# A change to a kernel

A Trainium2 kernel in Tile. Each change is traced through the code before it is run; then its result is given, and at the end why.

## The inputs

From the reference program:

~~~python
D_MODEL = 1024
BATCH = 1
SEQ = 512
DEPTH = 1
N_META = 16
SSM_WIDTH = 1024
SSM_GROUP = 16
SSM_GROUPS = SSM_WIDTH // SSM_GROUP
SSM_STATE = 64
DT_MIN = 1e-3
DT_MAX = 1e-1
HGRN_WIDTH = 1024
HGRN_HEAD_DIM = 128
HGRN_HEADS = HGRN_WIDTH // HGRN_HEAD_DIM
HGRN_CHUNK = 16
D_FF = 2816
CONV_WIDTH = 3
EPS = 1e-6
IN_COLS = SSM_WIDTH + 4 * HGRN_WIDTH + 2 * D_MODEL
GRID_W = 64
N_MEM = 256
HEAD_DIM = 64
NA_HEADS = 6
NA_WIDTH = NA_HEADS * HEAD_DIM
NA_WIN_ROWS = 8
NA_WIN_COLS = 16
RW_HEADS = 6
RW_WIDTH = RW_HEADS * HEAD_DIM
DECAY_LORA = 64
AAA_LORA = 64
GATE_LORA = 128
MEM_HEADS = 4
MEM_WIDTH = MEM_HEADS * HEAD_DIM
N_BRANCH = 3
N_EXPERTS = 16
EC_CAPACITY = 2
EXPERT_FF = 2 * D_MODEL
RMS_EPS = 1e-6
GN_EPS = 64e-5
IN_WIDTHS = (NA_WIDTH, NA_WIDTH, NA_WIDTH, RW_WIDTH, RW_WIDTH, RW_WIDTH, DECAY_LORA, AAA_LORA, GATE_LORA, MEM_WIDTH, D_MODEL, D_MODEL, D_MODEL)
D_IN = sum(IN_WIDTHS)
_drawn_inputs = setup_inputs
def setup_inputs(seed=0):
    out = dict(first_inputs(seed))
    for name, value in second_inputs(seed + 1).items():
        if name != "x":
            out[name + "_2"] = value
    return out
def setup_inputs(seed=0):
    import zlib
    import numpy as np
    out = dict(_drawn_inputs(seed))
    spreads = {}
    factors = {'ssm_lambda_re': 64.0,
     'ssm_b_re': 3.042,
     'ssm_b_im': 3.367,
     'ssm_c_re': 3.165,
     'ssm_c_im': 3.294,
     'hgrn_norm_g': 4.797,
     'ffn_norm_g': 2.764,
     'conv_b': 4.631,
     'norm_mix_g_2': 3.333,
     'norm_mem_g_2': 8.0,
     'na_rpb_2': 32.689,
     'rw_mu_w_2': 25.702,
     'rw_w2_2': 2.913,
     'rw_a0_2': 3.421,
     'rw_k_k_2': 55.52,
     'rw_k_a_2': 5.349,
     'rw_ln_g_2': 44.136,
     'rw_ln_b_2': 58.128,
     'norm_ffn_g_2': 11.905,
     'norm_final_g_2': 7.766}
    for name, (base, spread) in spreads.items():
        noise = np.random.default_rng([zlib.crc32(name.encode()), seed]).standard_normal(out[name].shape)
        drawn = base * np.exp(spread * noise) if base else spread * noise
        out[name] = jnp.asarray(drawn.astype(out[name].dtype))
    for name, factor in factors.items():
        out[name] = (out[name] * factor).astype(out[name].dtype)
    return out
~~~

## The kernel

This version passes the check below. Parts that the changes do not touch are left out, as marked.

~~~python
import math
from contextlib import ExitStack
import numpy as np
import concourse.bass as bass
import concourse.tile as tile
from concourse import mybir
F32 = mybir.dt.float32
F32R = mybir.dt.float32r
BF16 = mybir.dt.bfloat16
I32 = mybir.dt.int32
AF = mybir.ActivationFunctionType
ALU = mybir.AluOpType
AX = mybir.AxisListType
PSUM = bass.MemoryType.PSUM
DRAM = bass.MemoryType.DRAM
D = 1024
L1 = 528
LT = 516
EPS = 1e-6
def bc(ap, shape):
    return ap.to_broadcast(shape)
TWO = {}
class _Phase:
    def __init__(self, k, name, acc, ps):
        self.k, self.name, self.na, self.np = k, name, acc, ps
    def __enter__(self):
        k, tc = self.k, self.k.tc
        self.g = ExitStack()
        k.tp = self.g.enter_context(tc.tile_pool(name="t" + self.name, bufs=1))
        k.acc = self.g.enter_context(tc.tile_pool(name="a" + self.name, bufs=self.na, space=PSUM))
        k.ps = self.g.enter_context(tc.tile_pool(name="p" + self.name, bufs=self.np, space=PSUM))
    def __exit__(self, *a):
        return self.g.__exit__(*a)
class Kern:
    def __init__(self, tc, ap, ctx):
        self.tc = tc
        self.nc = tc.nc
        self.ap = ap
        self.ctx = ctx
        self.n = 0
        self.big = ctx.enter_context(tc.tile_pool(name="big", bufs=1))
        self.wp = ctx.enter_context(tc.tile_pool(name="wp", bufs=1))
        self.dr = ctx.enter_context(tc.tile_pool(name="dr", bufs=1, space=DRAM))
    def phase(self, name, acc=2, ps=4):
        return _Phase(self, name, acc, ps)
    nt = ("hA", "hB", "hcum", "hqin", "hf", "hlf", "hsg")
    nw = 544
    def nm(self, s):
        self.n += 1
        return f"{s}_{self.n}"
    def B(self, shape, tag, dt=F32):
        return self.big.tile(shape, dt, tag=tag, name=self.nm(tag))
    def T(self, shape, tag, dt=F32, bufs=1):
        return self.tp.tile(shape, dt, tag=tag, name=self.nm(tag), bufs=max(bufs, TWO.get(tag, 1)))
    def PS(self, shape, tag="ps"):
        return self.ps.tile(shape, F32, tag=tag, name=self.nm(tag))
    def ACC(self):
        return self.acc.tile([128, 2, 512], F32, tag="acc", name=self.nm("acc"))
    def ACC1(self):
        return self.acc.tile([128, 512], F32, tag="acc1", name=self.nm("acc1"))
    def consts(self):
        nc = self.nc
        self.ident = self.B([128, 128], "ident")
        nc.sync.dma_start(self.ident, self.ap["ident"])
        self.ones = self.B([128, 128], "ones")
        nc.gpsimd.memset(self.ones, 1.0 / D)
        self.pv = self.B([128, PV_W], "pv")
        nc.sync.dma_start(self.pv, self.ap["pv"])
    def pvc(self, name, i=0, n=1):
        o = PV[name][0] + i
        return self.pv[:, o:o + n]
    def split(self, hi, lo, src, eng=None):
        nc = self.nc
        nc.scalar.copy(hi, src)
        nc.vector.tensor_tensor(lo, src, hi.bitcast(F32), ALU.subtract)
    def load_w(self, src, nk):
        nc = self.nc
        out = []
        sv = src.rearrange("(k p) m -> p k m", p=128)
        for a in range(0, nk, 4):
            n = min(4, nk - a)
            raw = self.wp.tile([128, 4, 128], F32, tag="wraw", name=self.nm("wraw"), bufs=4)
            nc.sync.dma_start(raw[:, :n], sv[:, a:a + n])
            hi = self.wp.tile([128, 4, 128], F32R, tag="whi", name=self.nm("whi"), bufs=3)
            nc.scalar.copy(hi[:, :n], raw[:, :n])
            lo = self.wp.tile([128, 4, 128], F32R, tag="wlo", name=self.nm("wlo"), bufs=3)
            nc.vector.tensor_tensor(lo[:, :n], raw[:, :n], hi[:, :n].bitcast(F32), ALU.subtract)
            out += [(hi[:, k], lo[:, k]) for k in range(n)]
        return out
    def mm3(self, out, w, z, nk, sl, k0=0, first=True, last=True):
        nc = self.nc
        zh, zl = z
        for k in range(nk):
            wh, wl = w[k]
            for i, (a, b) in enumerate(((wh, zh), (wh, zl), (wl, zh))):
                nc.tensor.matmul(
                    out, a, b[:, k0 + k, sl],
                    start=(first and k == 0 and i == 0),
                    stop=(last and k == nk - 1 and i == 2),
                )
    def dense(self, src, z, off=0, width=264):
        w = self.load_w(src, 8)
        acc = self.ACC()
        for n in range(2):
            self.mm3(acc[:, n, :width], w, z, 8, slice(off + n * width, off + (n + 1) * width))
        return acc[:, :, :width]
    def sumsq(self, srcs, n, w):
        nc = self.nc
        acc = self.ACC() if n == 2 else self.ACC1().unsqueeze(1)
        nk = len(srcs)
        for k, s in enumerate(srcs):
            sq = self.T([128, self.nw], self.nt[k % 2])
            nc.scalar.activation(sq[:, :n * w], s, AF.Square)
            for i in range(n):
                nc.tensor.matmul(acc[:, i, :w], self.ones, sq[:, i * w:(i + 1) * w], start=(k == 0), stop=(k == nk - 1))
        return acc[:, :, :w]
    def rsqrt(self, out, src, eps, tmp, t2):
        nc = self.nc
        v = self.nc.vector
        v.tensor_scalar(tmp, src, eps, None, ALU.add)
        nc.scalar.activation(out, tmp, AF.Ln)
        nc.scalar.activation(out, out, AF.Exp, scale=-0.5)
        v.tensor_tensor(t2, out, out, ALU.mult)
        v.tensor_tensor(t2, t2, tmp, ALU.mult)
        v.tensor_scalar(t2, t2, -0.5, 1.5, ALU.mult, ALU.add)
        v.tensor_tensor(out, out, t2, ALU.mult)
    def rsqrt_small(self, out, x, t):
        v = self.nc.vector
        ti = t.bitcast(I32)
        oi = out.bitcast(I32)
        v.tensor_scalar(ti, x.bitcast(I32), 1, None, ALU.logical_shift_right)
        v.tensor_scalar(oi, ti, -1, 0x5F3759DF, ALU.mult, ALU.add)
        for _ in range(3):
            v.tensor_tensor(t, out, out, ALU.mult)
            v.scalar_tensor_tensor(t, t, -0.5, x, ALU.mult, ALU.mult)
            v.scalar_tensor_tensor(out, t, 1.5, out, ALU.add, ALU.mult)
    def rstd(self, srcs, n, w):
        ms = self.sumsq(srcs, n, w)
        r = self.T([128, n, w], self.nt[4])
        tmp = self.T([128, n, w], self.nt[5])
        t2 = self.T([128, n, w], self.nt[6])
        self.rsqrt(r, ms, EPS, tmp, t2)
        return r.rearrange("p n w -> p (n w)")
    def norm_split(self, h, gname, off, n, w, hi, lo):
        nc = self.nc
        m = n * w
        srcs = [h[:, k, off:off + m] for k in range(8)]
        r = self.rstd(srcs, n, w)
        for k in range(8):
            z = self.T([128, self.nw], self.nt[2 + k % 2])
            nc.vector.scalar_tensor_tensor(z[:, :m], srcs[k], self.pvc(gname, k), r, ALU.mult, ALU.mult)
            self.split(hi[:, k, off:off + m], lo[:, k, off:off + m], z[:, :m])
    def norm_plain(self, h, gname, off, n, w, out):
        srcs = [h[:, k, off:off + n * w] for k in range(8)]
        r = self.rstd(srcs, n, w)
        for k in range(8):
            self.nc.vector.scalar_tensor_tensor(out[:, k], srcs[k], self.pvc(gname, k), r, ALU.mult, ALU.mult)
    def cmul(self, ore, oim, xr, xi, ar, ai, t1, t2, eng):
        e = eng
        e.tensor_tensor(t1, xr, ar, ALU.mult)
        e.tensor_tensor(t2, xi, ai, ALU.mult)
        e.tensor_tensor(ore, t1, t2, ALU.subtract)
        e.tensor_tensor(t1, xr, ai, ALU.mult)
        e.tensor_tensor(t2, xi, ar, ALU.mult)
        e.tensor_tensor(oim, t1, t2, ALU.add)
    def s5_params(self):
# ... lines 167 to 174 left out
        S = self.T([128, 24, 32], "s5s")
        ix = [0]
        def t():
            ix[0] += 1
            return S[:, ix[0] - 1]
# ... lines 180 to 184 left out
        MAGIC = 12582912.0
# ... lines 186 to 192 left out
        v.scalar_tensor_tensor(r, kk, -c3, r, ALU.mult, ALU.add)
        v.tensor_scalar(r, r, math.pi, -math.pi, ALU.min, ALU.max)
        sn, sh = t(), t()
        nc.scalar.activation(sn, r, AF.Sin)
        nc.scalar.activation(sh, r, AF.Sin, scale=0.5)
        self.a1 = (t(), t())
        ar, ai = self.a1
        v.tensor_tensor(sh, sh, sh, ALU.mult)
        v.tensor_scalar(sh, sh, -2.0, 1.0, ALU.mult, ALU.add)
        v.tensor_tensor(ar, mag, sh, ALU.mult)
        v.tensor_tensor(ai, mag, sn, ALU.mult)
        t1, t2 = t(), t()
        self.a2 = (t(), t())
        self.a4 = (t(), t())
        a8 = (t(), t())
        self.cmul(*self.a2, *self.a1, *self.a1, t1, t2, v)
        self.cmul(*self.a4, *self.a2, *self.a2, t1, t2, v)
        self.cmul(*a8, *self.a4, *self.a4, t1, t2, v)
        self.a8r = self.T([128, 2, 32], "a8r")
        self.a8i = self.T([128, 2, 32], "a8i")
# ... lines 213 to 230 left out
        self.coef = (cr, ci)
    def lag_table(self, o, x, a, ps_, conj, eng):
        e = eng
        Or, Oi = o
        xr, xi = x
        ar, ai = (bc(w[:, ps_].unsqueeze(2), [128, 8, 16]) for w in a)
        t1 = self.T([128, 8, 16], "ct1")
        t2 = self.T([128, 8, 16], "ct2")
        e.tensor_tensor(t1, xr, ar, ALU.mult)
        e.tensor_tensor(t2, xi, ai, ALU.mult)
        e.tensor_tensor(Or, t1, t2, ALU.add if conj else ALU.subtract)
        e.tensor_tensor(t1, xi, ar, ALU.mult)
        e.tensor_tensor(t2, xr, ai, ALU.mult)
        e.tensor_tensor(Oi, t1, t2, ALU.subtract if conj else ALU.add)
    def tabs(self):
        self.t5 = self.B([128, 2, 2048], "A5")
        t6 = self.B([128, 4096], "A6")
        self.Er = t6[:, 0:1024].rearrange("p (a t h) -> p a t h", a=8, t=8)
        self.Ei = t6[:, 1024:2048].rearrange("p (a t h) -> p a t h", a=8, t=8)
        self.x8 = t6[:, 2048:4096]
        self.cblk = self.x8.rearrange("p (r a h) -> p r a h", r=2, a=32)
        self.nc.sync.dma_start(self.cblk, self.ap["cblk"])
        self.nc.vector.tensor_scalar(self.cblk[:, 1], self.cblk[:, 1], -1.0, None, ALU.mult)
    def s5_states(self, qt):
        nc = self.nc
        v = nc.vector
        if qt == 0:
            self.G = self.T([128, 1024], "G")
            self.tabs()
        ps_ = slice(8 * qt, 8 * qt + 8)
        Er, Ei = self.Er, self.Ei
        self.lag_table((Er[:, :, 7], Ei[:, :, 7]), (self.sb[:, 0, ps_], self.sb[:, 1, ps_]), self.coef, ps_, False, v)
        for o, i, a in ((6, 7, self.a1), (5, 7, self.a2), (4, 6, self.a2), (3, 7, self.a4), (2, 6, self.a4), (1, 5, self.a4), (0, 4, self.a4)):
            self.lag_table((Er[:, :, o], Ei[:, :, o]), (Er[:, :, i], Ei[:, :, i]), a, ps_, False, v)
        ET = self.t5[:, qt % 2].rearrange("p (a r m) -> p a r m", a=8, r=2)
        for q in range(4):
            pt = self.PS([128, 4, 128])
            for i in range(4):
                pr = 2 * q + i // 2
                nc.tensor.transpose(pt[:, i], (Er, Ei)[i % 2][:, pr].rearrange("p t h -> p (t h)"), self.ident)
            nc.scalar.copy(ET[:, 2 * q:2 * q + 2].rearrange("p a r m -> p (a r) m"), pt)
        pg = self.PS([128, 8, 32])
        for pr in range(8):
            for ri in range(2):
                nc.tensor.matmul(
                    pg[:, pr], (Er, Ei)[ri][:, pr].rearrange("p t h -> p (t h)"),
                    self.cblk[:, ri, 8 * qt + pr], start=(ri == 0), stop=(ri == 1))
        nc.scalar.copy(self.G[:, 256 * qt:256 * qt + 256], pg.rearrange("p a b -> p (a b)"))
        if qt == 3:
            dd = Er.rearrange("p a t h -> p (a t h)")
            nc.sync.dma_start(dd[96:128], self.ap["sdd"])
            v.tensor_tensor(self.G[96:128], self.G[96:128], dd[96:128], ALU.add)
        return ET
    def s5_u(self, z):
        nc = self.nc
        ud = self.dr.tile([1024, 8, 66], F32, name="ud")
        for j in range(8):
            acc = self.dense(self.ap["w_in"][:, 128 * j:128 * j + 128], z)
            u = self.T([128, 8, 66], "u", bufs=1)
            for n in range(2):
                nc.scalar.copy(
                    u[:, :, 33 * n:33 * n + 33].rearrange("p t c -> p c t"),
                    acc[:, n].rearrange("p (c t) -> p c t", t=8))
            nc.scalar.dma_start(ud[128 * j:128 * j + 128], u)
        self.U8 = self.B([128, 64, 66], "A2")
        udv = ud.rearrange("(g h) t c -> t h g c", h=16)
        for t in range(8):
            (nc.scalar if t % 2 else nc.gpsimd).dma_start(self.U8[16 * t:16 * t + 16], udv[t])
    def s5_inputs(self, qt, ET):
        nc = self.nc
        if qt == 0:
            self.SV = self.B([128, 66, 2, 32], "A3")
            nc.vector.memset(self.SV[:, 0], 0.0)
        SV = self.SV
        for q in range(2 * qt, 2 * qt + 2):
            pt = self.ACC()
            for i in range(4):
                pr = 4 * q + i
                for ri in range(2):
                    for par in range(2):
                        nc.tensor.matmul(
                            pt[64 * par:64 * par + 64, ri, 66 * i:66 * i + 65],
                            ET[:, pr % 8, ri, 64 * par:64 * par + 64],
                            self.U8[:, 2 * pr + par, 0:65], start=True, stop=True)
            for ri in range(2):
                nc.scalar.copy(
                    SV[:, 1:66, ri, 4 * q:4 * q + 4].rearrange("p c a -> p a c"),
                    pt[:, ri, :264].rearrange("p (a c) -> p a c", c=66)[:, :, 0:65])
    def s5_scan(self):
        v = self.nc.vector
        SV = self.SV
        for c in range(65):
            t1 = self.T([128, 2, 32], "sct1", bufs=2)
            t2 = self.T([128, 2, 32], "sct2", bufs=2)
            v.tensor_tensor(t1, SV[:, c], self.a8r, ALU.mult)
            v.tensor_tensor(t2, SV[:, c, ::-1], self.a8i, ALU.mult)
            v.tensor_tensor(t1, t1, SV[:, c + 1], ALU.add)
            v.tensor_tensor(SV[:, c + 1], t1, t2, ALU.add)
    def s5_out(self, qt, y):
        nc = self.nc
        v = nc.vector
        g = nc.gpsimd
        ps_ = slice(8 * qt, 8 * qt + 8)
        if qt == 0:
            self.sc = self.T([128, 2, 32, 16], "sb")
            nc.sync.dma_start(self.sc, self.ap["sc"])
        Fr, Fi = self.Er, self.Ei
        cneg = self.T([128, 8, 16], "hjunk")
        g.tensor_scalar(cneg, self.sc[:, 1, ps_], -1.0, None, ALU.mult)
        self.lag_table((Fr[:, :, 0], Fi[:, :, 0]), (self.sc[:, 0, ps_], cneg), self.a1, ps_, True, g)
        for o, i, a in ((1, 0, self.a1), (2, 0, self.a2), (3, 1, self.a2), (4, 0, self.a4), (5, 1, self.a4), (6, 2, self.a4), (7, 3, self.a4)):
            self.lag_table((Fr[:, :, o], Fi[:, :, o]), (Fr[:, :, i], Fi[:, :, i]), a, ps_, True, g)
        Kt = self.t5[:, qt % 2].rearrange("p (t m) -> p t m", t=8)
        g.memset(Kt, 0.0)
        for t in range(8):
            (nc.scalar if t % 2 else nc.gpsimd).dma_start(
                Kt[0:16 * t + 16, t], self.G[112 - 16 * t:128, 256 * qt:256 * qt + 256])
        yt = self.x8[0:66].rearrange("p (t m) -> p t m", t=8)
        for q in range(2):
            pts = [self.PS([128, 4, 128]), self.PS([128, 4, 128])]
            for i in range(8):
                gl = 8 * q + i
                gg = 16 * qt + gl
                pr, par = gl // 2, gl % 2
                p0 = 64 * par
                o = pts[par][:66, i // 2]
                nc.tensor.matmul(o, self.U8[:, gg], Kt[:, :, 16 * gl:16 * gl + 16], start=True, stop=False)
                for ri in range(2):
                    nc.tensor.matmul(
                        o, self.SV[p0:p0 + 64, :, ri, gg // 2],
                        (Fr, Fi)[ri][p0:p0 + 64, pr].rearrange("p t h -> p (t h)"),
                        start=False, stop=(ri == 1))
            ytv = yt[:, :, 128 * q:128 * q + 128].rearrange("c t (g r h) -> c r g t h", r=2, h=16)
            for par in range(2):
                nc.scalar.copy(ytv[:, par], pts[par][:66].rearrange("c g (t h) -> c g t h", h=16))
        for jj in range(2):
            j = 2 * qt + jj
            for th in range(2):
                pt = self.PS([128, 4, 66])
                for t in range(4):
                    nc.tensor.transpose(pt[:, t], yt[:, 4 * th + t, 128 * jj:128 * jj + 128], self.ident[:66, :66])
                sq = self.T([128, 4, 66], "gsq", bufs=1)
                nc.scalar.activation(sq, pt, AF.Square)
                v.scalar_tensor_tensor(sq, sq, 1.0 / 0.044715, pt, ALU.add, ALU.mult)
                nc.scalar.activation(sq, sq, AF.Tanh, scale=0.044715 * math.sqrt(2.0 / math.pi))
                v.scalar_tensor_tensor(
                    y[:, j].rearrange("p (c t) -> p t c", t=8)[:, 4 * th:4 * th + 4],
                    sq, 1.0, pt, ALU.add, ALU.mult)
    def hgrn_prep(self):
        nc = self.nc
        v = nc.vector
        m = self.T([128, 8], "lbm")
        e0 = self.T([128, 8], "lbe0")
        e1 = self.T([128, 8], "lbe1")
        l0 = self.pvc("lb", 0, 8)
        l1 = self.pvc("lb", 8, 8)
        v.tensor_tensor(m, l0, l1, ALU.max)
        v.tensor_tensor(e0, l0, m, ALU.subtract)
        v.tensor_tensor(e1, l1, m, ALU.subtract)
        nc.scalar.activation(e0, e0, AF.Exp)
        nc.scalar.activation(e1, e1, AF.Exp)
        v.tensor_tensor(e1, e1, e0, ALU.add)
        v.reciprocal(e1, e1)
        lb = self.T([128, 8], "lbv")
        self.fmul = self.T([128, 8], "fmul")
        self.fadd = self.T([128, 8], "fadd")
        v.tensor_tensor(lb, e0, e1, ALU.mult)
        v.tensor_scalar(self.fmul, lb, -0.5, 0.5, ALU.mult, ALU.add)
        v.tensor_tensor(self.fadd, lb, self.fmul, ALU.add)
        self.hg2 = self.T([128, 1], "hg2")
        v.tensor_scalar(self.hg2, self.pvc("hgrn_g"), 2.0, None, ALU.mult)
        self.reset = self.T([128, 17, 32], "reset")
        nc.gpsimd.memset(self.reset, 1.0)
        nc.gpsimd.memset(self.reset[:, :, 0:1], 0.0)
        self.cmask = self.T([128, 32], "cmask", I32)
        nc.sync.dma_start(self.cmask, self.ap["cmask"])
        self.PT = []
        for i in range(2):
            pt = self.T([128, 5, 32], f"PT{i}")
            nc.gpsimd.memset(pt, 0.0)
            self.PT.append(pt)
        self.VX = []
        for i in range(2):
            vx = self.T([128, 2, 4, 128], f"VX{i}")
            nc.gpsimd.memset(vx, 0.0)
            self.VX.append(vx)
    def hgrn_alt(self):
        a = self.B([128, 4096], "A5")
        b = self.B([128, 4096], "A6")
        d = {}
        for x, tags in ((a, (("hf", 544), ("hlf", 544), ("hcum", 544), ("hA", 544), ("hB", 544), ("hqin", 544), ("hsg", 528))),
                        (b, (("hkot", 512), ("hon", 640), ("hmt", 256), ("hvv", 544), ("hsm", 51)))):
            o = 0
            for t, n in tags:
                d[t] = x[:, o:o + n]
                o += n
        return d
    def hgrn_head(self, h, z, yb, alt=None):
        nc = self.nc
        v = nc.vector
        W = self.ap["w_in"]
        def T(tag, shape=(128, 17, 32), dt=F32, bufs=1):
            if alt is not None and tag in alt:
                n = 1
                for d in shape[1:]:
                    n *= d
                x = alt[tag][0:shape[0], 0:n]
                if len(shape) == 3:
                    x = x.rearrange("p (a b) -> p a b", a=shape[1])
                return x
            return self.T(list(shape), tag, dt, bufs)
        def body(t):
            return t.rearrange("p c s -> p (c s)")[:, 16:544].rearrange("p (n w) -> p n w", n=2)
        def flat(t):
            return t.rearrange("p c s -> p (c s)")
        accf = self.dense(W[:, 2048 + 128 * h:2176 + 128 * h], z)
        f = T("hf")
        fb = body(f)
        nc.scalar.activation(fb, accf, AF.Tanh, scale=0.5)
        v.tensor_scalar(fb, fb, self.fmul[:, h:h + 1], self.fadd[:, h:h + 1], ALU.mult, ALU.add)
        nc.gpsimd.memset(flat(f)[:, 0:16], 1.0)
        acci = self.dense(W[:, 3072 + 128 * h:3200 + 128 * h], z)
        vv = T("hvv")
        nc.scalar.copy(body(vv), acci)
        nc.gpsimd.memset(flat(vv)[:, 0:16], 0.0)
        accg = self.dense(W[:, 4096 + 128 * h:4224 + 128 * h], z)
        sg = T("hsg", (128, 2, 264))
        nc.scalar.activation(sg, accg, AF.Tanh, scale=0.5)
        v.scalar_tensor_tensor(sg, sg, 1.0, accg, ALU.add, ALU.mult)
        sgf = sg.rearrange("p n w -> p (n w)")
        accq = self.dense(W[:, 1024 + 128 * h:1152 + 128 * h], z)
        lf = T("hlf")
        nc.scalar.activation(flat(lf), flat(f), AF.Ln)
        v.tensor_scalar(flat(f), flat(f), -1.0, 1.0, ALU.mult, ALU.add)
        cum = T("hcum")
        v.tensor_tensor_scan(flat(cum), flat(self.reset), flat(lf), 0.0, ALU.mult, ALU.add)
        v.tensor_tensor(lf, cum, bc(cum[:, :, 15:16], [128, 17, 32]), ALU.subtract)
        A = T("hA")
# ... lines 469 to 472 left out
        nc.scalar.activation(sm[:, 0], cum[:, :, 15], AF.Exp)
        nc.scalar.activation(sm[:, 1], lf[:, :, 31], AF.Exp)
        nc.scalar.activation(sm[:, 2], cum[:, :, 31], AF.Exp)
        v.tensor_tensor(body(A), accq, body(A), ALU.mult)
        nc.gpsimd.memset(flat(A)[:, 0:16], 0.0)
        v.tensor_tensor(flat(Bm), flat(Bm), flat(f), ALU.mult)
        qin = T("hqin")
        v.tensor_tensor(qin, A, bc(sm[:, 0].unsqueeze(2), [128, 17, 32]), ALU.mult)
        ko = T("hlf")
        v.tensor_tensor(ko, Bm, bc(sm[:, 1].unsqueeze(2), [128, 17, 32]), ALU.mult)
        scp = self.PS([128, 5, 32])
        for b in range(4):
            for j in range(4):
                c = 1 + 4 * b + j
                nc.tensor.matmul(scp[32 * j:32 * j + 32, b], Bm[:, c], A[:, c], start=True, stop=True)
        nc.tensor.matmul(scp[0:32, 4], Bm[:, 0], A[:, 0], start=True, stop=True)
        PT = self.PT[h % 2]
        v.copy_predicated(PT[:, 0:4], bc(self.cmask.unsqueeze(1), [128, 4, 32]), scp[:, 0:4])
        v.copy_predicated(PT[0:32, 4], self.cmask[0:32], scp[0:32, 4])
        kt = T("hkot", (128, 4, 128))
        pt = self.PS([128, 4, 128])
        for b in range(4):
            nc.tensor.transpose(pt[:, b], flat(ko)[:, 32 + 128 * b:160 + 128 * b], self.ident)
# ... lines 496 to 499 left out
        for j in range(4):
            r = slice(32 * j, 32 * j + 32)
            for i in range(2):
                (nc.scalar.copy if j % 2 else v.tensor_copy)(self.VX[i][r, :, j], pt[r, 2 * i:2 * i + 2])
        mt = T("hmt", (32, 2, 128))
        pm = self.PS([128, 4, 128])
        nc.tensor.transpose(pm[0:32, 0], flat(ko)[:, 0:32], self.ident)
        nc.tensor.transpose(pm[0:32, 1], flat(vv)[:, 0:32], self.ident)
        nc.scalar.copy(mt, pm[0:32, 0:2])
        om = self.PS([128, 4, 128])
        nc.tensor.matmul(om[0:32, 0], PT[0:32, 4], mt[:, 1], start=True, stop=True)
        nc.tensor.matmul(om[:, 1], mt[:, 0], mt[:, 1], start=True, stop=True)
        S = T("hS", (128, 128), bufs=3)
        nc.scalar.copy(S, om[:, 1])
        o = self.PS([128, 4, 128])
        for b in range(4):
# ... lines 516 to 518 left out
            for j in range(4):
                r = slice(32 * j, 32 * j + 32)
                c = 1 + 4 * b + j
                nc.tensor.matmul(o[r, b], PT[r, b], vx[r, j], start=True, stop=False)
                nc.tensor.matmul(o[r, b], qin[:, c], S, start=False, stop=True)
                S2 = T("hS", (128, 128), bufs=3)
                v.scalar_tensor_tensor(S2, S, sm[:, 2, c:c + 1], wps[:, j], ALU.mult, ALU.add)
                S = S2
        ss = T("hss", (128, 5))
        junk = T("hjunk", (128, 128))
        for b in range(4):
            nc.scalar.activation(junk, o[:, b], AF.Square, accum_out=ss[:, b:b + 1])
# ... lines 531 to 544 left out
        g = self.hg2
        v.scalar_tensor_tensor(yb[:, h, 16:528], pt.rearrange("p a b -> p (a b)"), g, sgf[:, 16:528], ALU.mult, ALU.mult)
        pm = self.PS([128, 4, 128])
        nc.tensor.transpose(pm[:, 0, 0:32], on[0:32, 4], self.ident[0:32, 0:32])
        v.scalar_tensor_tensor(yb[:, h, 0:16], pm[:, 0, 16:32], g, sgf[:, 0:16], ALU.mult, ALU.mult)
    def first_rest(self, z, y, yb):
        nc = self.nc
        v = nc.vector
        w = LT // 2
        t0 = L1 - LT
        A = self.ap
# ... lines 556 to 561 left out
        for j in range(8):
            acc = self.dense(A["ssm_w_glu"][:, 128 * j:128 * j + 128], (yh, yl), t0, w)
            t = self.T([128, 2, w], ("hf", "hlf")[j % 2])
            nc.scalar.activation(t, acc, AF.Tanh, scale=0.25)
            tf = t.rearrange("p n w -> p (n w)")
# ... lines 567 to 570 left out
        for k in range(8):
            self.split(bh[:, k, t0:], bl[:, k, t0:], yb[:, k, t0:])
        mh = self.B([128, 8, L1], "A1", F32R)
        ml = self.B([128, 8, L1], "A4", F32R)
        for j in range(8):
            c = slice(128 * j, 128 * j + 128)
            ts = []
            for i, (src, x) in enumerate(((A["w_ssm_proj"], (ah, al)), (A["w_hgrn_proj"], (bh, bl)))):
                acc = self.dense(A["w_in"][:, 5120 + 1024 * i + 128 * j:5248 + 1024 * i + 128 * j], z, t0, w)
                t = self.T([128, 2, w], (("hf", "hlf"), ("hA", "hB"))[i][j % 2])
                nc.scalar.activation(t, acc, AF.Tanh, scale=0.5)
                acc = self.dense(src[:, c], x, t0, w)
# ... lines 583 to 596 left out
        slots = (("A1", "A4"), ("A2", "A3"), ("A1", "A4"))
        parts = []
        def up(g):
# ... lines 600 to 602 left out
            for j in range(a, b):
                cv = []
                for i in range(2):
                    acc = self.dense(A["w_up"][:, 2816 * i + 128 * j:2816 * i + 128 * j + 128], (zh, zl), t0, w)
                    x = self.T([128, 2, w], (("hf", "hlf"), ("hA", "hB"))[i][j % 2])
                    nc.scalar.copy(x, acc)
                    xf = x.rearrange("p n w -> p (n w)")
# ... lines 610 to 621 left out
        def down(g):
            a, b = groups[g]
            n = b - a
            for j in range(8):
                wt = self.load_w(A["w_down"][128 * a:128 * b, 128 * j:128 * j + 128], n)
                acc = self.ACC()
                self.mm3(acc[:, 0], wt, parts[g], n, slice(0, 512))
                hv = h[:, j, 16:528]
                v.scalar_tensor_tensor(hv, acc[:, 0], 0.5, hv, ALU.mult, ALU.add)
# ... lines 631 to 639 left out
    def first(self):
        with self.phase("tp1"):
            return self.first_()
    def first_(self):
# ... lines 644 to 652 left out
        self.hgrn_prep()
        self.s5_u(z)
        yb = self.B([128, 8, L1], "A4")
        self.hgrn_head(0, z, yb)
        for q in range(4):
            self.s5_inputs(q, self.s5_states(q))
        self.hgrn_head(1, z, yb)
        self.s5_scan()
        self.hgrn_head(2, z, yb)
        y = self.B([128, 8, L1], "A1")
        for q in range(4):
            self.s5_out(q, y)
        alt = self.hgrn_alt()
        for hd in range(3, 8):
            self.hgrn_head(hd, z, yb, alt if hd % 2 else None)
        return self.first_rest(z, y, yb)
    def dense2(self, srcs, z, evac, nk=8):
        for i, src in enumerate(srcs):
            w = self.load_w(src, nk)
            acc = self.ACC1()
            self.mm3(acc, w, z, nk, slice(0, 512))
            evac(i, acc)
    def softmax_rows(self, s, ssum, n):
        nc = self.nc
        m = self.T([128, n], "smx", bufs=4)
        nc.vector.tensor_reduce(m, s, AX.X, ALU.max, negate=True)
        for i in range(n):
            nc.scalar.activation(s[:, i], s[:, i], AF.Exp, bias=m[:, i:i + 1], accum_out=ssum[:, i:i + 1])
    def attn_tail(self, s, n, vt, out):
        nc = self.nc
        pt = self.PS([128, n, 2, 128])
        for i in range(n):
            for hf in range(2):
                nc.tensor.transpose(pt[:, i, hf], s[:, i, 128 * hf:128 * hf + 128], self.ident)
        P = self.T([128, n, 2, 128], "attP", bufs=2)
        nc.scalar.copy(P, pt)
        for i in range(n):
            for hf in range(2):
                nc.tensor.matmul(out(i), P[:, i, hf], vt(i, hf), start=(hf == 0), stop=(hf == 1))
    def na(self, z, yh, yl):
        nc = self.nc
        v = nc.vector
        W = self.ap["w_in_2"]
        mask = self.T([128, 4, 32], "namask")
# ... lines 697 to 699 left out
        for pr in range(3):
            t = {}
            def ev(i, acc):
                x = self.T([128, 512], ("naq", "nak", "nav")[i])
                t[i] = x
                xv = x.rearrange("p (w r) -> p w r", r=8)
                av = acc.rearrange("p (r w) -> p w r", r=8)
                if i == 0:
                    nc.scalar.activation(xv, av[:, ::-1, ::-1], AF.Copy, scale=0.125)
                else:
                    nc.scalar.copy(xv, av)
            self.dense2([W[:, 384 * i + 128 * pr:384 * i + 128 * pr + 128] for i in range(3)], z, ev)
            q, k, vv = t[0], t[1], t[2]
            vt = self.T([128, 4, 2, 128], "navt")
            for b in range(2):
                p = self.PS([128, 2, 2, 128])
                for j in range(2):
                    c = cb[2 * b + j]
                    for hf in range(2):
                        nc.tensor.transpose(p[:, j, hf], vv[:, 8 * c + 128 * hf:8 * c + 128 * hf + 128], self.ident)
                nc.scalar.copy(vt[:, 2 * b:2 * b + 2], p)
            o = self.PS([128, 4, 2, 64])
            ssum = self.T([128, 2, 4], "nass", bufs=2)
            for hh in range(2):
                h = 2 * pr + hh
                p0 = 64 * hh
                bt = self.T([128, 8, 48], "nabt", bufs=2)
                src = self.ap["rpb"][h]
# ... lines 728 to 758 left out
    def mem_kv(self):
# ... lines 760 to 768 left out
        W = self.ap["w_mem_kv_2"]
        acc = self.ACC1().rearrange("p (j t) -> p j t", j=2)
# ... lines 771 to 774 left out
        acc = self.ACC1().rearrange("p (j t) -> p j t", j=2)
# ... lines 776 to 790 left out
        def ev(i, acc):
            x = self.T([128, 512], ("naq", "nak")[i])
            nc.scalar.activation(x, acc, AF.Copy, scale=0.125)
            qs.append(x)
        self.dense2([self.ap["w_in_2"][:, 2560 + 128 * i:2688 + 128 * i] for i in range(2)], z, ev)
        for pr in range(2):
# ... lines 797 to 822 left out
    def rw_setup(self, z):
        nc = self.nc
        v = nc.vector
        W = self.ap["w_in_2"]
# ... lines 827 to 853 left out
        def ev(i, acc):
            nc.scalar.copy(lat[0], acc)
            nc.scalar.copy(lat[1], acc[:, ::-1])
# ... lines 857 to 873 left out
        for i in range(2):
            m = self.dr.tile([66560], F32, name=self.nm("rwdm"))
            ds = [self.dr.tile([66560], F32, name=self.nm("rwdd")) for _ in range(2)]
# ... lines 877 to 879 left out
    def rw_mix(self, pr, z):
        nc = self.nc
        v = nc.vector
        W = self.ap["w_in_2"]
        out = self.rwmixed
        def ev(i, acc):
            for hh in range(2):
                h = 2 * pr + hh
                xx = self.T([128, 512], "x0", bufs=2)
                a = acc[64 * hh:64 * hh + 64]
                nc.scalar.copy(xx[0:64], a)
                nc.scalar.copy(xx[64:128], a[:, ::-1])
                o = self.T([128, 512], ("rwr", "rwk", "rwv")[i], bufs=2)
                v.tensor_scalar(o, xx, self.om[:, i, h:h + 1], None, ALU.mult)
                v.scalar_tensor_tensor(o[:, 1:], xx[:, :-1], self.prm[:, i, h:h + 1], o[:, 1:], ALU.mult, ALU.add)
                out[h, i] = o
# ... lines 896 to 899 left out
    def rw_front(self, h):
# ... lines 901 to 904 left out
        AR, BK = self.rwA[:, h % 2], self.rwB[:, h % 2]
# ... lines 906 to 941 left out
        P = AR[:, :, 64:128]
# ... lines 943 to 960 left out
        pr, hh = h // 2, h % 2
# ... lines 962 to 976 left out
        QQ, X = self.rwQ[h % 2], self.rwX[h % 2]
        m = self.rwm
        def mask(i, n=4):
            return bc(m[:, i].unsqueeze(1), [128, n, 64])
# ... lines 981 to 992 left out
        A = self.T([64, 16, 16], "rwb0")
        g.dma_start(A, self.blk_diag(dm))
        IT = self.T([64, 16, 16], "rwb1")
# ... lines 996 to 1022 left out
        R = BK
# ... lines 1024 to 1034 left out
    def blk_full(self, t, d):
        return t.rearrange("(c d r) -> d c r", c=8, d=2)[d, :, 0:4096].rearrange("c (t s) -> t c s", t=64)
    def blk_diag(self, t):
        return bass.AP(tensor=t.tensor, offset=t.offset, ap=[[1040, 64], [64, 16], [1, 16]])
    def rw_back(self, h):
# ... lines 1040 to 1042 left out
        AR, BK, QQ, X = self.rwA[:, h % 2], self.rwB[:, h % 2], self.rwQ[h % 2], self.rwX[h % 2]
        R = BK
# ... lines 1045 to 1049 left out
        def mask(i, n=4):
            return bc(m[:, i].unsqueeze(1), [128, n, 64])
# ... lines 1052 to 1060 left out
        DT = self.T([128, 8, 64], "m4")
# ... lines 1062 to 1066 left out
        def stage(lhsT, rhs):
            p = self.PS([128, 8, 64])
            for c in range(8):
                for d in range(2):
                    nc.tensor.matmul(p[os[d], c], lhsT[os[d], c], rhs[os[d], c], start=True, stop=True)
            return p
        XT = self.T([128, 8, 64], "m5")
# ... lines 1074 to 1081 left out
        WT = self.T([128, 8, 64], "m1")
# ... lines 1083 to 1106 left out
        H = self.T([128, 8, 64], "m6")
# ... lines 1108 to 1136 left out
        def ev(i, acc):
            nc.scalar.activation(sg, acc, AF.Tanh, scale=0.5)
            v.tensor_scalar(sg, sg, 0.5, 0.5, ALU.mult, ALU.add)
# ... lines 1140 to 1153 left out
        for pr in range(3):
# ... lines 1155 to 1164 left out
    def merge_units(self, z, gate, wname, y, nk, tags, first):
        A = self.ap
# ... lines 1167 to 1170 left out
            def ev1(i, acc):
                self.nc.scalar.activation(t, acc, AF.Tanh, scale=0.5)
            def ev2(i, acc):
                v.scalar_tensor_tensor(t, t, 1.0, acc, ALU.add, ALU.mult)
                m = self.merged[:, j]
                if first:
                    self.nc.scalar.copy(m, t)
                else:
                    v.tensor_tensor(m, m, t, ALU.add)
# ... lines 1180 to 1182 left out
    def second(self, x):
        nc = self.nc
        mid = ExitStack()
        mp = mid.enter_context(self.tc.tile_pool(name="mid", bufs=1))
        self.nw = 512
        xd = self.dr.tile([1024, 512], F32, name="xd")
# ... lines 1189 to 1194 left out
        mem_l = mp.tile([128, 2, 512], F32R, tag="meml", name="meml")
# ... lines 1196 to 1202 left out
        with self.phase("2b", 2, 6):
# ... lines 1204 to 1206 left out
            def filler(n):
                for _ in range(n):
                    if fill:
                        fill.pop(0)()
            self.rw_setup(z)
            self.rwmixed, self.rwst = {}, {}
            def run(*gens):
                gens = list(gens)
                while gens:
                    for x in list(gens):
                        if next(x, gens) is gens:
                            gens.remove(x)
            def filler(n):
                for _ in range(n):
                    if fill:
                        yield
                        yield
                        fill.pop(0)()
                yield
            def ahead(h):
                if h % 2 == 0:
                    yield from self.rw_mix(h // 2, z)
                yield from self.rw_front(h)
# ... lines 1230 to 1240 left out
    def tok_rstd(self, x, rs):
        nc = self.nc
        ss = self.T([128, 4], "mss")
        t = self.T([128, 4], "mst")
        for b in range(4):
            j = self.T([128, D], "mjunk")
            nc.scalar.activation(j, x[:, b], AF.Square, accum_out=ss[:, b:b + 1])
        nc.vector.tensor_scalar(ss, ss, 1.0 / D, EPS, ALU.mult, ALU.add)
        self.rsqrt_small(rs, ss, t)
    def moe(self, xd):
        nc = self.nc
        v = nc.vector
        A = self.ap
# ... lines 1254 to 1270 left out
            def ev(j, acc):
                xj = self.T([128, 512], "mact", bufs=2)
                v.scalar_tensor_tensor(xj, acc, 0.5, xr[j], ALU.mult, ALU.add)
                pt = self.PS([128, 4, 128])
                for b in range(4):
                    nc.tensor.transpose(pt[:, b], xj[:, 128 * b:128 * b + 128], self.ident)
                nc.scalar.copy(x2[:, :, 128 * j:128 * j + 128], pt)
                nc.tensor.matmul(lg, wr[:, j], xj, start=(j == 0), stop=(j == 7))
# ... lines 1279 to 1389 left out
    def experts(self, xe, tv, slot, x2, cst):
        nc = self.nc
        v = nc.vector
        A = self.ap
# ... lines 1394 to 1396 left out
        def chunk(src):
            n = ix[0]
            tag = early[n] if n < len(early) else late[n % len(late)]
            ix[0] += 1
            t = self.T([128, 4, D], tag) if tag[0] == "S" else self.B([128, 4, D], tag)
            nc.sync.dma_start(t, src.rearrange("(k p) f -> p k f", p=128))
            return t
# ... lines 1404 to 1448 left out
PV = {}
PV_W = 0
def _pv(name, n):
    global PV_W
    PV[name] = (PV_W, n)
    PV_W += n
# ... lines 1455 to 1457 left out
def chan(a):
    a = np.asarray(a)
    a = a.reshape(-1, a.shape[-1])
    return np.concatenate([r.reshape(-1, 128).T for r in a], axis=1)
def layout(I):
    I = {k: np.asarray(v) for k, v in I.items()}
# ... lines 1464 to 1467 left out
    def put(n, a):
        s, w = PV[n]
        pv[:, s:s + w] = a
# ... lines 1471 to 1484 left out
    o["hT"] = np.ascontiguousarray(h.T)
    def st(a):
        return a.reshape((32, 2, 64) + a.shape[2:])
    lr = st(I["ssm_lambda_re"][0]).transpose(1, 2, 0).reshape(128, 32)
# ... lines 1489 to 1493 left out
    sc = [st(I[n][0].transpose(0, 2, 1)).transpose(1, 2, 0, 3).reshape(128, 32, 16) for n in ("ssm_c_re", "ssm_c_im")]
    o["sc"] = np.ascontiguousarray(np.stack(sc, 1))
    cb = np.zeros((128, 2, 32, 2, 16), f)
    for par in range(2):
# ... lines 1498 to 1508 left out
    def dk(a):
        a = np.broadcast_to(a, (2, 384))
        return a.reshape(2, 6, 64).transpose(0, 2, 1).reshape(128, 6)
# ... lines 1512 to 1537 left out
        key = (32, 24, 8, 0)[b] + np.arange(32)
# ... lines 1539 to 1542 left out
    o["cmask"] = np.tile((s[:, None] <= s[None, :]).astype(np.int32), (4, 1))
# ... lines 1544 to 1549 left out
    o["moec"] = np.concatenate([
        (p[:, None] % 16 == p[None, :] % 16).astype(f), np.tile(np.arange(64, dtype=f), (128, 1)),
# ... lines 1552 to 1554 left out
def kernel(**inputs):
    import concourse.bacc as bacc
    from concourse.bass_utils import run_bass_kernel_spmd
    nc = bacc.Bacc("TRN2", target_bir_lowering=False, num_devices=1)
    arrays = {n: np.ascontiguousarray(a) for n, a in layout(inputs).items()}
    ap = {n: nc.dram_tensor(n, a.shape, mybir.dt.from_np(a.dtype), kind="ExternalInput").ap() for n, a in arrays.items()}
    ap["out"] = nc.dram_tensor("out", (512, D), F32, kind="ExternalOutput").ap()
    with tile.TileContext(nc) as tc, ExitStack() as ctx:
        k = Kern(tc, ap, ctx)
        k.second(k.first())
    r = run_bass_kernel_spmd(nc, [arrays], core_ids=[0])
    return r.results[0]["out"].reshape(1, 512, D)
~~~

## The check

Each version is built for the chip and then run in the instruction-level simulator with its race detector on. The run must end, and the outputs must be finite and agree with the reference within bounds. A version can fail by a data race, a semaphore race, a deadlock, NaN or inf, wrong values, a read of memory that it has not written, or a refusal by the build. The simulator fills memory that was never written with NaN and refuses most reads of bytes that still belong to an earlier tile. Tile gives a tile its slot at its first write; tiles of one tag take their slots in the order in which the code first writes them, while other ready work may be reordered; a deadlock over slots is found when the kernel is built.

## Change 1, to the kernel above

~~~diff
--- before.py
+++ after.py
@@ -58,6 +58,16 @@
         return self.acc.tile([128, 2, 512], F32, tag="acc", name=self.nm("acc"))
     def ACC1(self):
         return self.acc.tile([128, 512], F32, tag="acc1", name=self.nm("acc1"))
+    def run(self, *gens):
+        st = [[0, n, g] for n, g in gens]
+        while st:
+            x = min(st, key=lambda x: x[0] / x[1])
+            x[0] += 1
+            if next(x[2], st) is st:
+                st.remove(x)
+    def seq(self, f, n):
+        for i in range(n):
+            yield from f(i)
     def consts(self):
         nc = self.nc
         self.ident = self.B([128, 128], "ident")
@@ -262,6 +272,9 @@
         self.lag_table((Er[:, :, 7], Ei[:, :, 7]), (self.sb[:, 0, ps_], self.sb[:, 1, ps_]), self.coef, ps_, False, v)
         for o, i, a in ((6, 7, self.a1), (5, 7, self.a2), (4, 6, self.a2), (3, 7, self.a4), (2, 6, self.a4), (1, 5, self.a4), (0, 4, self.a4)):
             self.lag_table((Er[:, :, o], Ei[:, :, o]), (Er[:, :, i], Ei[:, :, i]), a, ps_, False, v)
+            if o % 2:
+                yield
+        yield
         ET = self.t5[:, qt % 2].rearrange("p (a r m) -> p a r m", a=8, r=2)
         for q in range(4):
             pt = self.PS([128, 4, 128])
@@ -269,18 +282,22 @@
                 pr = 2 * q + i // 2
                 nc.tensor.transpose(pt[:, i], (Er, Ei)[i % 2][:, pr].rearrange("p t h -> p (t h)"), self.ident)
             nc.scalar.copy(ET[:, 2 * q:2 * q + 2].rearrange("p a r m -> p (a r) m"), pt)
+        yield
         pg = self.PS([128, 8, 32])
         for pr in range(8):
-            for ri in range(2):
-                nc.tensor.matmul(
-                    pg[:, pr], (Er, Ei)[ri][:, pr].rearrange("p t h -> p (t h)"),
-                    self.cblk[:, ri, 8 * qt + pr], start=(ri == 0), stop=(ri == 1))
+            for hf in range(2):
+                for ri in range(2):
+                    nc.tensor.matmul(
+                        pg[64 * hf:64 * hf + 64, pr], (Er, Ei)[ri][:, pr, 4 * hf:4 * hf + 4].rearrange("p t h -> p (t h)"),
+                        self.cblk[:, ri, 8 * qt + pr], start=(ri == 0), stop=(ri == 1))
         nc.scalar.copy(self.G[:, 256 * qt:256 * qt + 256], pg.rearrange("p a b -> p (a b)"))
         if qt == 3:
             dd = Er.rearrange("p a t h -> p (a t h)")
             nc.sync.dma_start(dd[96:128], self.ap["sdd"])
             v.tensor_tensor(self.G[96:128], self.G[96:128], dd[96:128], ALU.add)
-        return ET
+        yield
+        self.s5_inputs(qt, ET)
+        yield
     def s5_u(self, z):
         nc = self.nc
         ud = self.dr.tile([1024, 8, 66], F32, name="ud")
@@ -326,25 +343,44 @@
             v.tensor_tensor(t2, SV[:, c, ::-1], self.a8i, ALU.mult)
             v.tensor_tensor(t1, t1, SV[:, c + 1], ALU.add)
             v.tensor_tensor(SV[:, c + 1], t1, t2, ALU.add)
+            if c % 3 == 2:
+                yield
+        self.s5_turn()
+    def s5_turn(self):
+        nc = self.nc
+        SV = self.SV
+        t = self.t5.rearrange("p a b -> p (a b)")[0:64, 0:2112].rearrange("p (c a) -> p c a", a=32)
+        nc.vector.tensor_copy(t, SV[0:64, :, 1])
+        nc.scalar.copy(SV[0:64, :, 1], SV[64:128, :, 0])
+        nc.vector.tensor_copy(SV[64:128, :, 0], t)
     def s5_out(self, qt, y):
         nc = self.nc
         v = nc.vector
         g = nc.gpsimd
         ps_ = slice(8 * qt, 8 * qt + 8)
+        Kt = self.t5[:, 0].rearrange("p (t m) -> p t m", t=8)
+        F = self.t5[:, 1].rearrange("p (a r m) -> p a r m", a=8, r=2)
         if qt == 0:
             self.sc = self.T([128, 2, 32, 16], "sb")
             nc.sync.dma_start(self.sc, self.ap["sc"])
-        Fr, Fi = self.Er, self.Ei
-        cneg = self.T([128, 8, 16], "hjunk")
-        g.tensor_scalar(cneg, self.sc[:, 1, ps_], -1.0, None, ALU.mult)
-        self.lag_table((Fr[:, :, 0], Fi[:, :, 0]), (self.sc[:, 0, ps_], cneg), self.a1, ps_, True, g)
-        for o, i, a in ((1, 0, self.a1), (2, 0, self.a2), (3, 1, self.a2), (4, 0, self.a4), (5, 1, self.a4), (6, 2, self.a4), (7, 3, self.a4)):
-            self.lag_table((Fr[:, :, o], Fi[:, :, o]), (Fr[:, :, i], Fi[:, :, i]), a, ps_, True, g)
-        Kt = self.t5[:, qt % 2].rearrange("p (t m) -> p t m", t=8)
-        g.memset(Kt, 0.0)
+            g.memset(Kt, 0.0)
         for t in range(8):
             (nc.scalar if t % 2 else nc.gpsimd).dma_start(
                 Kt[0:16 * t + 16, t], self.G[112 - 16 * t:128, 256 * qt:256 * qt + 256])
+        Fr, Fi = self.Er, self.Ei
+        cneg = self.T([128, 8, 16], "hjunk")
+        v.tensor_scalar(cneg, self.sc[:, 1, ps_], -1.0, None, ALU.mult)
+        self.lag_table((Fr[:, :, 0], Fi[:, :, 0]), (self.sc[:, 0, ps_], cneg), self.a1, ps_, True, v)
+        yield
+        for o, i, a in ((1, 0, self.a1), (2, 0, self.a2), (3, 1, self.a2), (4, 0, self.a4), (5, 1, self.a4), (6, 2, self.a4), (7, 3, self.a4)):
+            self.lag_table((Fr[:, :, o], Fi[:, :, o]), (Fr[:, :, i], Fi[:, :, i]), a, ps_, True, v)
+            if o % 2:
+                yield
+        for ri in range(2):
+            for par in range(2):
+                f = (Fr, Fi)[ri][64 * par:64 * par + 64].rearrange("p a t h -> p a (t h)")
+                (nc.scalar.copy if ri == par else v.tensor_copy)(F[64 * ri:64 * ri + 64, :, par], f)
+        yield
         yt = self.x8[0:66].rearrange("p (t m) -> p t m", t=8)
         for q in range(2):
             pts = [self.PS([128, 4, 128]), self.PS([128, 4, 128])]
@@ -352,17 +388,13 @@
                 gl = 8 * q + i
                 gg = 16 * qt + gl
                 pr, par = gl // 2, gl % 2
-                p0 = 64 * par
                 o = pts[par][:66, i // 2]
                 nc.tensor.matmul(o, self.U8[:, gg], Kt[:, :, 16 * gl:16 * gl + 16], start=True, stop=False)
-                for ri in range(2):
-                    nc.tensor.matmul(
-                        o, self.SV[p0:p0 + 64, :, ri, gg // 2],
-                        (Fr, Fi)[ri][p0:p0 + 64, pr].rearrange("p t h -> p (t h)"),
-                        start=False, stop=(ri == 1))
+                nc.tensor.matmul(o, self.SV[:, :, par, gg // 2], F[:, pr, par], start=False, stop=True)
             ytv = yt[:, :, 128 * q:128 * q + 128].rearrange("c t (g r h) -> c r g t h", r=2, h=16)
             for par in range(2):
                 nc.scalar.copy(ytv[:, par], pts[par][:66].rearrange("c g (t h) -> c g t h", h=16))
+            yield
         for jj in range(2):
             j = 2 * qt + jj
             for th in range(2):
@@ -376,6 +408,7 @@
                 v.scalar_tensor_tensor(
                     y[:, j].rearrange("p (c t) -> p t c", t=8)[:, 4 * th:4 * th + 4],
                     sq, 1.0, pt, ALU.add, ALU.mult)
+            yield
     def hgrn_prep(self):
         nc = self.nc
         v = nc.vector
@@ -449,16 +482,20 @@
         nc.scalar.activation(fb, accf, AF.Tanh, scale=0.5)
         v.tensor_scalar(fb, fb, self.fmul[:, h:h + 1], self.fadd[:, h:h + 1], ALU.mult, ALU.add)
         nc.gpsimd.memset(flat(f)[:, 0:16], 1.0)
+        yield
         acci = self.dense(W[:, 3072 + 128 * h:3200 + 128 * h], z)
         vv = T("hvv")
         nc.scalar.copy(body(vv), acci)
         nc.gpsimd.memset(flat(vv)[:, 0:16], 0.0)
+        yield
         accg = self.dense(W[:, 4096 + 128 * h:4224 + 128 * h], z)
         sg = T("hsg", (128, 2, 264))
         nc.scalar.activation(sg, accg, AF.Tanh, scale=0.5)
         v.scalar_tensor_tensor(sg, sg, 1.0, accg, ALU.add, ALU.mult)
         sgf = sg.rearrange("p n w -> p (n w)")
+        yield
         accq = self.dense(W[:, 1024 + 128 * h:1152 + 128 * h], z)
+        yield
         lf = T("hlf")
         nc.scalar.activation(flat(lf), flat(f), AF.Ln)
         v.tensor_scalar(flat(f), flat(f), -1.0, 1.0, ALU.mult, ALU.add)
@@ -473,6 +510,7 @@
         nc.scalar.activation(sm[:, 0], cum[:, :, 15], AF.Exp)
         nc.scalar.activation(sm[:, 1], lf[:, :, 31], AF.Exp)
         nc.scalar.activation(sm[:, 2], cum[:, :, 31], AF.Exp)
+        yield
         v.tensor_tensor(body(A), accq, body(A), ALU.mult)
         nc.gpsimd.memset(flat(A)[:, 0:16], 0.0)
         v.tensor_tensor(flat(Bm), flat(Bm), flat(f), ALU.mult)
@@ -480,6 +518,7 @@
         v.tensor_tensor(qin, A, bc(sm[:, 0].unsqueeze(2), [128, 17, 32]), ALU.mult)
         ko = T("hlf")
         v.tensor_tensor(ko, Bm, bc(sm[:, 1].unsqueeze(2), [128, 17, 32]), ALU.mult)
+        yield
         scp = self.PS([128, 5, 32])
         for b in range(4):
             for j in range(4):
@@ -489,6 +528,7 @@
         PT = self.PT[h % 2]
         v.copy_predicated(PT[:, 0:4], bc(self.cmask.unsqueeze(1), [128, 4, 32]), scp[:, 0:4])
         v.copy_predicated(PT[0:32, 4], self.cmask[0:32], scp[0:32, 4])
+        yield
         kt = T("hkot", (128, 4, 128))
         pt = self.PS([128, 4, 128])
         for b in range(4):
@@ -506,6 +546,7 @@
         nc.tensor.transpose(pm[0:32, 0], flat(ko)[:, 0:32], self.ident)
         nc.tensor.transpose(pm[0:32, 1], flat(vv)[:, 0:32], self.ident)
         nc.scalar.copy(mt, pm[0:32, 0:2])
+        yield
         om = self.PS([128, 4, 128])
         nc.tensor.matmul(om[0:32, 0], PT[0:32, 4], mt[:, 1], start=True, stop=True)
         nc.tensor.matmul(om[:, 1], mt[:, 0], mt[:, 1], start=True, stop=True)
@@ -524,6 +565,7 @@
                 S2 = T("hS", (128, 128), bufs=3)
                 v.scalar_tensor_tensor(S2, S, sm[:, 2, c:c + 1], wps[:, j], ALU.mult, ALU.add)
                 S = S2
+            yield
         ss = T("hss", (128, 5))
         junk = T("hjunk", (128, 128))
         for b in range(4):
@@ -653,18 +695,14 @@
         self.hgrn_prep()
         self.s5_u(z)
         yb = self.B([128, 8, L1], "A4")
-        self.hgrn_head(0, z, yb)
-        for q in range(4):
-            self.s5_inputs(q, self.s5_states(q))
-        self.hgrn_head(1, z, yb)
-        self.s5_scan()
-        self.hgrn_head(2, z, yb)
+        head = lambda h, alt=None: self.hgrn_head(h, z, yb, alt)
+        self.run((13, head(0)), (40, self.seq(self.s5_states, 4)))
+        self.run((13, head(1)), (13, head(2)), (22, self.s5_scan()))
         y = self.B([128, 8, L1], "A1")
-        for q in range(4):
-            self.s5_out(q, y)
+        self.run((39, self.seq(lambda i: head(3 + i), 3)), (44, self.seq(lambda q: self.s5_out(q, y), 4)))
         alt = self.hgrn_alt()
-        for hd in range(3, 8):
-            self.hgrn_head(hd, z, yb, alt if hd % 2 else None)
+        for hd in range(6, 8):
+            self.run((1, head(hd, alt if hd % 2 else None)))
         return self.first_rest(z, y, yb)
     def dense2(self, srcs, z, evac, nk=8):
         for i, src in enumerate(srcs):
~~~

### Trace

1. The diff, hunk by hunk.
- `run` and `seq` are added: `run` steps the generator with the smallest trips/weight.
- `s5_states` becomes a generator. The `pg` matmuls are split into two 64-row halves, and `s5_inputs` is called inside.
- `s5_scan` yields every three trips, then calls `s5_turn`, which exchanges half-partitions of SV (A3) through `t5` (A5).
- `s5_out` fixes Kt at `t5[:, 0]`, adds F at `t5[:, 1]`, moves the lag tables to the Vector engine, and merges two matmuls into one of K=128.
- `hgrn_head` gains yields. Its tags are hf, hvv, hsg, hlf, hcum, hA, hB, hqin, hkot; its PSUM tags are acc and ps.
- `first_` runs head 0 with the states, heads 1 and 2 with the scan, and heads 3 to 5 in sequence with `s5_out`. Heads 6 and 7 run alone.

2. Does `run` end its generators? `next(x[2], st) is st` is true only on exhaustion, when the entry is removed. The lambdas return generators, and `seq` passes through them. This closes.

3. `pg` halves: the stationary operand is `[:, pr, 4*hf:4*hf+4]`, 4*16 = 64 columns. The output is partitions 64hf to 64hf+63, and the moving operand is 32 columns. Could the second half's start clear the first half's bits? The Trainium skill's PSUM page limits the clearing to the quadrants written, and the halves use quadrants 0-1 and 2-3. Pairs `pr` open and close one after another. The values equal the old 128-row product.

4. `s5_turn`: call the old SV rows re/par0 and re/par1 at index 0, and im/par0 and im/par1 at index 1. `t` takes SV[0:64,:,1] = im par0, with 66*32 = 2112 floats inside the 4096 of `t5`. Then SV[0:64,:,1] takes re par1, and SV[64:128,:,0] takes im par0. Afterwards index 0 holds re,im of par0 and index 1 holds re,im of par1. Each copy has one SBUF input, and the start partitions are 0 or 64.

5. F: ri=0, par=0 puts Fr[0:64] in F[0:64,:,0]. ri=1, par=0 puts Fi[0:64] in F[64:128,:,0]. par=1 fills slot 1 from rows 64:128. The matmul `self.SV[:, :, par, gg // 2]` by `F[:, pr, par]` therefore sums re and im of the same parity, 66 rows by 128 columns. This agrees with the two removed matmuls.

6. Kt is zeroed only at qt 0. Each quarter writes the same rows `0:16 * t + 16` of plane t with 256 columns, so the zero area stays zero. The overwrite waits on the previous quarter's matmuls through Tile's tracking of the tile. No stale value remains.

7. Run 1: head 0 with the states. The states use ct1, ct2, G, A5, A6, A3 and PS/ACC. The head's acc tiles are consumed by writes into its own tags, with no second head alive. `pt = self.ACC()` in `s5_inputs` is evacuated into SV at once. `accq` stays live across two yields, holding one of two acc slots until `body(A)` reads it. The other slot can rotate. No cycle is visible here.

8. Run 2: `(13, head(1)), (13, head(2)), (22, self.s5_scan())`. The first minimum is taken, so the trips are h1 s1, h2 s1, scan, scan, h1 s2, h2 s2 and so on. With equal weights head 2 follows each segment of head 1. The order of acc tiles is f1, f2, i1, i2, g1, g2, q1, q2. `phase("tp1")` uses acc=2, so there are two slots of two banks.

9. How many slots do the SBUF tags have? `T` uses `bufs=max(bufs, TWO.get(tag, 1))`, and `TWO = {}` is printed. The local `T` in the head passes its default bufs=1 for hvv and hsg when `alt` is None, and heads 1 and 2 get no alt. So hvv and hsg have one slot each. Some lines of `first_` are left out, but nothing printed fills TWO.

10. Does f2 drain? Its Tanh writes hf of head 2, which waits for hf1. The last visible reader of hf1 is `v.tensor_tensor(flat(Bm), flat(Bm), flat(f), ALU.mult)`, which needs no accq1. Other ready work may be reordered, so f2 can drain.

11. Does g2 drain? `nc.scalar.activation(sg, accg, AF.Tanh, scale=0.5)` of head 2 is the first write of its hsg, so it needs the release of sg1. sg1 is read as `sgf[:, 16:528]` and `sgf[:, 0:16]` at the very end of head 1. So g2 holds its slot until head 1 has finished.

12. Does i2 drain? `nc.scalar.copy(body(vv), acci)` needs the release of hvv1, whose printed last reader is `nc.tensor.transpose(pm[0:32, 1], flat(vv)[:, 0:32], self.ident)`. That pm tile comes after scp1 in the ps tag's first-write order. scp1 multiplies Bm by A, and A includes `v.tensor_tensor(body(A), accq, body(A), ALU.mult)`. So i2 waits for q1.

13. The middle trip: q1 is the seventh acc tile. Its first write comes after those of i2 and g2, and it needs a slot that one of them holds. i2 waits for q1. g2 waits for the end of head 1, which also waits for q1. Both slots are held, and the cycle closes on every schedule. Reordering cannot help, since the first writes within a tag keep code order.

14. A second fault lies under it. `self.VX[i][r, :, j]` is written by both heads, and i indexes block pairs, not heads. In trip order h1 s8 writes VX, h2 s8 overwrites it, and only then does head 1's block loop read `vx[r, j]`. The line choosing `vx` is left out, but only the two VX tiles exist. Even with more slots per tag, head 1 would use head 2's values. `self.PT[h % 2]` is separate for 1 and 2.

15. Run 3: its heads are in sequence, so VX and the tags are not shared by two live heads. `hjunk` is shared with cneg, whose readers all come before the next yield. A5's Kt and F are free of the alt views until run 3 ends. This closes.

16. Ranking: the slot cycle among acc, hsg and hvv in run 2 is met when the kernel is built, before any value is computed. The VX overwrite would give wrong finite values if the build went through. The forecast is a deadlock over slots.

Verdict before the run: it deadlocks (chance of passing: 3 in 100).

### Result

The version deadlocked.

~~~text
DeadlockException: Deadlock detected!
Tile A6_906_5060 (needed by I-5621, InstMemset from kernel.py::489) is waiting for a slot of tag 'A6' of pool 'big' (bufs=1); all of that tag's slots are held by A6_121_844.
Tile Z1_1356_8508 (needed by I-8509, InstDMACopy from kernel.py::630) is waiting for a slot of tag 'Z1' of pool 'big' (bufs=1); all of that tag's slots are held by Z1_5_80.
Tile A5_905_5059 (needed by I-5558, InstMemset from kernel.py::484) is waiting for a slot of tag 'A5' of pool 'big' (bufs=1); all of that tag's slots are held by A5_120_843.
Tile hf_570_3183 (needed by I-3186, InstMemset from kernel.py::484) is waiting for a slot of tag 'hf' of pool 'ttp1' (bufs=1); all of that tag's slots are held by hf_297_1986.
Tile hvv_325_2151 (needed by I-2153, InstMemset from kernel.py::489) is waiting for a slot of tag 'hvv' of pool 'ttp1' (bufs=1); all of that tag's slots are held by hvv_317_2087.
Tile hlf_409_2563 (needed by I-2564, InstTensorTensor from kernel.py::520) is waiting for a slot of tag 'hlf' of pool 'ttp1' (bufs=1); all of that tag's slots are held by hlf_391_2508.
Tile hsm_395_2518 (needed by I-2519, InstActivation from kernel.py::510) is waiting for a slot of tag 'hsm' of pool 'ttp1' (bufs=1); all of that tag's slots are held by hsm_390_2504.
Tile hA_393_2514 (needed by I-2515, InstActivation from kernel.py::506) is waiting for a slot of tag 'hA' of pool 'ttp1' (bufs=1); all of that tag's slots are held by hA_388_2500.
Tile hB_394_2516 (needed by I-2517, InstActivation from kernel.py::508) is waiting for a slot of tag 'hB' of pool 'ttp1' (bufs=1); all of that tag's slots are held by hB_389_2502.
Tile acc_372_2366 (needed by I-2367, InstMatmult from kernel.py::106) is waiting for a slot of tag 'acc' of pool 'atp1' (bufs=2); all of that tag's slots are held by acc_324_2102, acc_352_2266.
[cut]
~~~

## Trying a fix

Step 13's cycle, with steps 11 and 12: `acc_372` is q1, waiting for slots held by `acc_324` (i2) and `acc_352` (g2); `hvv_325` waits for head 1's `hvv_317`. The message is cut before any `hsg` line. Running heads 1 and 2 in sequence also cures step 14's VX overwrite.

~~~diff
--- before.py
+++ after.py
@@ -698,5 +698,5 @@
         head = lambda h, alt=None: self.hgrn_head(h, z, yb, alt)
         self.run((13, head(0)), (40, self.seq(self.s5_states, 4)))
-        self.run((13, head(1)), (13, head(2)), (22, self.s5_scan()))
+        self.run((26, self.seq(lambda i: head(1 + i), 2)), (22, self.s5_scan()))
         y = self.B([128, 8, L1], "A1")
         self.run((39, self.seq(lambda i: head(3 + i), 3)), (44, self.seq(lambda q: self.s5_out(q, y), 4)))
~~~

With one head live, every earlier acc tile drains before q1, and head 2's hvv and hsg wait only for a head 1 traced to its end. The scan takes no PSUM tile. VX is read before its next head writes it. The hidden risk is run 3: o, likely om, and the two pts tiles fill all four ps slots, but pts drains without the head. The new turn and F layout are also untested. Passing is likely. Chance of passing: 87 in 100.

The patched version passed the check.

The patched version passed, so the build ends and the values agree; it was not run on a chip. The patch cures the fault. It gives up the overlap of heads 1 and 2 with each other and keeps the scan beside them. Keeping that overlap would take more slots for the heads' shared tags and separate VX tiles. That `om` holds a slot until the end of its head was a guess at left-out lines. No run tested the other hunks alone.

## Why change 1 failed

The rule comes from the message: with `bufs=2`, a third `acc` tile waits while both slots are held. Before the change each head ran to its end before the next one, which protected its one-slot tags.

The message also shows a second knot that the trace did not find. Head 1's `ko = T("hlf")` is `hlf_409`, waiting behind head 2's `hlf_391`. That tile is still to be read into `hsm_395`, which waits for head 1's `hsm_390`, and that is read in the state chain that follows from `ko`. The rule is the same: two live heads must not take the one-slot tags in crossed order. More `acc` slots alone would therefore likely not have built (not run).

The waits on A5, A6 and Z1 follow from the stopped heads. Running the heads in sequence unties both knots while the scan still interleaves.

On a chip. The build stops while the instructions are being ordered, so no program exists and nothing reaches a chip.

The trace in hindsight. The forecast was right and for the right cause. Steps 8 to 13 decided it, and they hold. The list of the head's tags in step 1 is incomplete: it leaves out `hsm`, `hmt`, `hon`, `hS`, `hss` and `hjunk`, among others. The trace missed the separate `hlf`/`hsm` cycle, which the message lists. The message bears out step 10: `hf_570` waits on `hf_297`, head 2's, so that tile did get its slot. Step 14's overwrite of VX rested partly on the left-out choice of `vx` and was not run by itself; the patched version runs heads 1 and 2 in sequence and does not have it. The pass also bears out the trace's finding that runs 1 and 3 close.

To carry over. When two instances of one routine are interleaved as generators, list every tag that both use and each tile's last reader. If the second instance takes the shared PSUM slots but can drain only into one-slot tiles that the first still holds, and the first needs another PSUM slot before it can release those tiles, the build deadlocks. The same can happen between SBUF tags alone: the first instance waits for a one-slot tag that the second holds, and the second must wait for one that the first holds.
